# A change to a kernel

A Trainium2 kernel in raw Bass. Each change is traced through the code before it is run; then its result is given, and at the end why.

## The inputs

From the reference program:

~~~python
D_MODEL = 2048
BATCH = 1
SEQ = 256
DEPTH = 2
CHUNK = 64
N_MIXERS = 2
Q_BLOCK = 128
MLA_HEADS = 16
QK_NOPE = 128
QK_ROPE = 64
V_HEAD = 128
Q_LORA = 512
KV_LORA = 512
ROPE_THETA = 10000.0
MLA_QK = QK_NOPE + QK_ROPE
MLA_WIDTH = MLA_HEADS * V_HEAD
MLA_IN = Q_LORA + KV_LORA + QK_ROPE + MLA_WIDTH
ML_HEADS = 8
ML_QK = 128
ML_V = 256
ML_QK_WIDTH = ML_HEADS * ML_QK
ML_WIDTH = ML_HEADS * ML_V
CONV_W = 4
ML_IN = 2 * ML_QK_WIDTH + 2 * ML_WIDTH + 2 * ML_HEADS + ML_WIDTH
ALPHA = (2 * DEPTH) ** 0.25
BETA = (8 * DEPTH) ** -0.25
EPS = 1e-6
DEPTH_2 = 1
HEAD_DIM = 128
N_HEADS_A = D_MODEL // 256
N_KV_A = max(1, N_HEADS_A // 4)
N_HEADS_B = D_MODEL // 256
GRID_W = 64
NA_ROWS = 8
NA_COLS = 16
ROPE_AXIS_DIM = HEAD_DIM // 2
D_FF = -(-(8 * D_MODEL) // (3 * 256)) * 256
NORM_EPS = 1e-6
D_IN = sum(IN_SPLITS)
_drawn_inputs = setup_inputs
def setup_inputs(seed=0):
    out = dict(first_inputs(seed))
    for name, value in second_inputs(seed + 1).items():
        if name != "x":
            out[name + "_2"] = value
    return out
def setup_inputs(seed=0):
    import zlib
    import numpy as np
    out = dict(_drawn_inputs(seed))
    spreads = {}
    factors = {'mla_q_norm': 8.0,
     'mla_kv_norm': 8.0,
     'ml_conv_b': 8.0,
     'ml_head_norm': 8.0,
     'b_ada_2': 3.21,
     'norm1_w_2': 8.0,
     'q_norm_w_2': 8.0,
     'k_norm_w_2': 8.0,
     'nat_rpb_2': 8.0,
     'norm2_w_2': 3.644}
    for name, (base, spread) in spreads.items():
        noise = np.random.default_rng([zlib.crc32(name.encode()), seed]).standard_normal(out[name].shape)
        drawn = base * np.exp(spread * noise) if base else spread * noise
        out[name] = __import__('jax').numpy.asarray(drawn.astype(out[name].dtype))
    for name, factor in factors.items():
        out[name] = (out[name] * factor).astype(out[name].dtype)
    return out
~~~

## The kernel

This version passes the check below. Parts that the changes do not touch are left out, as marked.

~~~python
from contextlib import ExitStack
import concourse.bass as bass
from concourse import mybir
import numpy as np
ALU = mybir.AluOpType
ACT = mybir.ActivationFunctionType
AX_X = mybir.AxisListType.X
F32 = mybir.dt.float32
F32R = mybir.dt.float32r
I32 = mybir.dt.int32
P = 128
SEQ = 256
TOK = SEQ // P
D = 2048
KD = D // P
COLS = 1024
HALF = 512
RING = 4
# ... lines 19 to 26 left out
N_A, N_KV, HD = 8, 2, 128
GRID_W, NA_COLS, REL_R, REL_C = 64, 16, 6, 31
HD_SCALE = float(HD) ** -0.5
D_FF = 5632
KF = D_FF // P
FFN_PASSES = D_FF // HALF
# ... lines 33 to 55 left out
B_KB = B_QB + 16
B_VB = B_KB + 16
B_MERGE = B_VB + 16
B_WO = B_MERGE + 96
B_FFN = B_WO + 32
B_DOWN = B_FFN + 16 * FFN_PASSES
TURN_PLAN = (
    "c:dve z0:act kr:act krt@0:act z1@1:act cT:split8 krT:act qn0@1:act qn1:act qr:act kn0:dve kn1:act qrT:dve "
# ... lines 64 to 73 stand in the diff
SPLIT_BASE = {}
_total = {"act": 0, "dve": 0, "split": 0, "taps": 0, "product": 0}
_group, _last = 1, {0: None, 1: None}
for _entry in TURN_PLAN:
    _name, _who = _entry.split(":")
    _name, _, _at = _name.partition("@")
# ... lines 80 to 85 left out
    FREED[_name] = (_kind, _total[_kind])
# ... lines 87 to 103 left out
ADA_BESIDE = {"z0": 16, "z1": 16, "mo0": 16, "mo1": 16, "mlq": 4, "mlk": 12, "mv0": 14, "mv1": 20, "mo_0": 18,
              "mo_1": 18, "mz0": 6, "mz1": 6, "lo0": 16, "lo1": 14,
              "qa": 16, "kb": 8, "vb": 16, "ga0": 12, "ga1": 12, "gb0": 12, "gb1": 12, "oa0": 4, "ob0": 4, "oa1": 4,
# ... lines 107 to 112 stand in the diff
N_UNITS = sum(ADA_BESIDE.values()) // KD
def two_block_kernel(nc, positions, x, xT, pack, const, gate_b, qk_norm, rpbT, mla_w_in, mla_w_qb, mla_w_kvb,
                     mla_w_out, ml_w_in, ml_w_out, ln_w, ln_b, w_ada, b_ada, w_in, w_oa, w_ob, w_out, w_gate, w_up,
# ... lines 116 to 118 left out
    with ExitStack() as ctx:
        def at(name, kb, shape, dt=F32):
            return nc.alloc_sbuf_tensor_at(name, shape, dt, offset=BASE + int(kb * K))
        def sem(name):
            return ctx.enter_context(nc.semaphore(name))
        raw = at("raw", 0, [P, RING, COLS])
        hi = at("hi", 16, [P, RING, COLS], F32R)
        lo = at("lo", 32, [P, RING, COLS], F32R)
        XH = at("XH", 48, [P, KD, SEQ], F32R)
        XL = at("XL", 64, [P, KD, SEQ], F32R)
        X = at("X", 80, [P, TOK, D])
# ... lines 130 to 164 left out
        qa_tok = at("qa_tok", 128, [P, TOK, N_A, HD])
        yaL = at("yaL", 128, [P, N_A, SEQ], F32R)
        g_row = at("g_row", 136, [P, D])
        qaT = at("qaT", 144, [P, N_A, SEQ])
        yaH = at("yaH", 144, [P, N_A, SEQ], F32R)
        qbT = at("qbT", 152, [P, N_A, SEQ])
        ybH = at("ybH", 152, [P, N_A, SEQ], F32R)
# ... lines 172 to 185 stand in the diff
        xsq = at("xsq", 64, [P, 2 * TOK, COLS])
        g2_row = at("g2_row", 96, [P, D])
        final_row = at("final_row", 56, [P, D])
        tmp = at("tmp", 200, [P, COLS])
        ident = at("ident", 204, [P, P])
# ... lines 191 to 202 left out
        nmax2 = at("nmax2", 206.96875, [P, 32])
        rsum2 = at("rsum2", 207.09375, [P, 32])
        rinv2 = at("rinv2", 207.21875, [P, 32])
# ... lines 206 to 237 left out
        ps = ctx.enter_context(nc.psum_tensor("ps", [P, 8 * HALF], F32))
        w_landed = [sem(f"w_landed{i}") for i in range(RING)]
        hi_ready, lo_ready = sem("hi_ready"), sem("lo_ready")
        block_done = sem("block_done")
        tiles_turned = sem("tiles_turned")
        turn_done = sem("turn_done")
        tile_split = sem("tile_split")
        taps_done = sem("taps_done")
        product_done = sem("product_done")
        freed_sem = {"act": sem("act_freed"), "dve": sem("dve_freed"), "split": tile_split, "taps": taps_done,
                     "product": product_done}
        ada_landed = [sem(f"ada_landed{i}") for i in range(RING)]
        ada_used = sem("ada_used")
        acc_zero = sem("acc_zero")
        bias_landed = [sem(f"bias_landed{i}") for i in range(4)]
        s_dve, s_act = sem("s_dve"), sem("s_act")
        events = {}
        def ev(name):
            if name not in events:
                events[name] = sem("e_" + name)
            return events[name]
# ... lines 259 to 267 stand in the diff
            o = PACK[name][0] + k
            return pk[:, o:o + 1]
        def complete(name):
            if name in BANKS_BEFORE:
                return tiles_turned, BANKS_BEFORE[name] + 4
            return (block_done, LAST_BLOCK[name]) if name in LAST_BLOCK else (turn_done, TURN_COUNT[name])
        def grp(name):
            return GROUP[name] * 4 * HALF
        def T(name, tok, w=COLS):
            g = grp(name) + tok * 2 * HALF
            return ps[:, g:g + w]
        def landed(n, j):
            two = max(0, min(n + 1, B_DOWN) - B_FFN)
            two = (two + RING - 1 - j) // RING if two > 0 else 0
            return 16 * (n // RING + 1 + two)
        def acc_part(u):
            vec, part = u // 4, (u % 4) * HALF
# ... lines 285 to 287 left out
        flat = "p a b -> p (a b)"
# ... lines 289 to 292 left out
        def _(sp):
            def rows(w, k):
                return w[bass.ds(k * P, P), :] if not isinstance(k, int) else w[k * P:(k + 1) * P, :]
            def stream(n0, nb, source):
                first = 0
                if n0 == 0:
                    for j in range(RING):
                        dst, src = source(j, j)
# ... lines 301 to 303 left out
                    first = 1
                with sp.Fori(first, nb // RING) as g:
                    for j in range(RING):
                        dst, src = source(RING * g + j, j)
# ... lines 308 to 373 left out
        def _(pool):
# ... lines 375 to 426 left out
            pool.wait_ge(*complete("gates"))
# ... lines 428 to 441 left out
            for part in range(2):
                load("rel", rel[64 * part:64 * part + 31, :, :], rpbT[:, :, 5:11])
                load("rel", rel[64 * part + 32:64 * part + 63, :, :], rpbT[:, :, 4:10])
            ada_units(11, 12)
# ... lines 446 to 454 stand in the diff
        def _(act):
            own = [0]
            def link(ins):
                own[0] += 1
                ins.then_inc(s_act, 1)
                act.wait_ge(s_act, own[0])
            def hi_block(n, j, count):
                act.wait_ge(w_landed[j], count)
                if not isinstance(n, int) or n >= RING:
                    act.wait_ge(block_done, n - RING + 1)
                nc.scalar.copy(hi[:, j, :], raw[:, j, :]).then_inc(hi_ready, 1)
            def first4(n0):
                for j in range(RING):
                    hi_block(n0 + j, j, landed(n0 + j, j))
            def first3(n0):
                for j in range(RING - 1):
                    hi_block(n0 + j, j, landed(n0 + j, j))
            def fourth(n0):
                hi_block(n0 + 3, 3, landed(n0 + 3, 3))
            def rest(n0, nb, g0=1):
                c0 = landed(n0, 0)
                with act.Fori(g0, nb // RING) as g:
                    for j in range(RING):
                        hi_block(RING * g + (n0 + j), j, 16 * g + c0)
            def rest_blocks(n0, b0, b1, before=lambda b: None):
                for b in range(b0, b1):
                    before(b)
                    hi_block(n0 + b, b % RING, landed(n0 + b, b % RING))
# ... lines 483 to 487 left out
            def each_tok(name, dst, func=None, scale=1.0, width=COLS, src=lambda ap: ap):
                turn(name)
                for tok in range(TOK):
                    if func is not None:
                        ins = nc.scalar.activation(dst(tok), src(T(name, tok, width)), func)
                    elif scale != 1.0:
                        ins = nc.scalar.mul(dst(tok), src(T(name, tok, width)), scale)
                    else:
                        ins = nc.scalar.copy(dst(tok), src(T(name, tok, width)))
                ins.then_inc(freed_sem["act"], 1)
            def whole(name, dst, scale=1.0, width=4 * HALF):
                g = turn(name)
                src = ps[:, g:g + width]
                (nc.scalar.mul(dst, src, scale) if scale != 1.0 else nc.scalar.copy(dst, src)) \
                    .then_inc(freed_sem["act"], 1)
# ... lines 503 to 516 left out
            def half_squares(q, event, scratch, toks=range(TOK)):
                for tok in toks:
                    act.wait_ge(ev(event), 2 * q + tok + 1)
                    nc.scalar.activation(scratch(tok, q), X[:, tok, q * COLS:(q + 1) * COLS], ACT.Square,
                                         accum_out=ss[:, 2 * q + tok:2 * q + tok + 1]).then_inc(ev("x_squares"), 1)
# ... lines 522 to 524 left out
                nc.scalar.mul(h_norm[:, 0, :], X[:, 0, :], ry[:, 0:1]).then_inc(ev("h_normed"), 1)
            def attention(S, units, pr, prT, nm, rs, keys, H):
                for i in range(units + 6):
# ... lines 528 to 534 stand in the diff
                        nc.scalar.copy(prT[:, u % 2, 0:nk], ps[:, b:b + nk]).then_inc(S["copied"], 1)
                    if i < units:
                        u = i
                        nk = keys(u)
# ... lines 539 to 550 stand in the diff
                if q == 0:
                    first4(B_C)
            act.wait_ge(ev("pack"), 16)
# ... lines 554 to 560 left out
            for i in range(4):
                if i >= 2:
                    act.wait_ge(ev("c_squares"), i - 1)
                nc.scalar.activation(tmp[:, (i % 2) * HALF:(i % 2 + 1) * HALF], ps[:, g + i * HALF:g + (i + 1) * HALF],
                                     ACT.Square, accum_out=ss[:, i:i + 1]).then_inc(ev("c_squares"), 1)
            act.wait_ge(ev("small1"), 16)
            nc.scalar.copy(small_hi[:, :, :], small_raw[:, :, :]).then_inc(ev("small_hi"), 1)
# ... lines 568 to 570 left out
            act.wait_ge(*complete("kr"))
            nc.scalar.copy(krf[:, :], ps[0:ROPE, grp("kr"):grp("kr") + SEQ]).then_inc(freed_sem["act"], 1)
# ... lines 573 to 694 left out
            for name, kc0, kc1 in (("biasa", 0, 40), ("biasb", 40, GRID_W)):
# ... lines 696 to 701 left out
                ins.then_inc(freed_sem["act"], 1)
# ... lines 703 to 705 left out
            act.wait_ge(freed_sem["dve"], FREED["ada1"][1])
# ... lines 707 to 715 left out
            each_tok("kva", lambda t: kva_tok[:, t].rearrange(flat), width=HALF)
            rest(B_QB, 16)
            first4(B_KB)
            whole("qb", qbT[:, :, :].rearrange(flat), HD_SCALE)
# ... lines 720 to 740 stand in the diff
            first4(B_WO)
            for name in ("mTa", "mTb"):
                g = grp(name)
# ... lines 744 to 762 left out
            act.wait_ge(freed_sem["dve"], FREED["ada2"][1])
# ... lines 764 to 798 left out
        def _(dve):
# ... lines 800 to 806 left out
            def link(ins):
                after(mark(ins))
            def lo_block(n, j):
                dve.wait_ge(hi_ready, n + 1)
                nc.vector.tensor_tensor(lo[:, j, :], raw[:, j, :], hi[:, j, :].bitcast(F32), ALU.subtract) \
                  .then_inc(lo_ready, 1)
            def ada_block(u, k):
                acc, init = acc_part(u)
                m = 16 * u + k
                if k == 0:
                    dve.wait_ge(bias_landed[init], 16)
                else:
                    dve.wait_ge(ada_used, m)
                dve.wait_ge(ada_landed[m % RING], 16 * (m // RING + 1))
                nc.vector.scalar_tensor_tensor(out=acc, in0=ada_raw[:, m % RING, :], scalar=c_act[:, k:k + 1], in1=acc,
                                               op0=ALU.mult, op1=ALU.add).then_inc(ada_used, 1)
            def first4(n0):
                for j in range(RING):
                    lo_block(n0 + j, j)
            def first3(n0):
                for j in range(RING - 1):
                    lo_block(n0 + j, j)
            def rest(n0, nb, name=None, hooks=(), g0=1):
                if name not in ADA_BESIDE and not hooks:
                    with dve.Fori(g0, nb // RING) as g:
                        for j in range(RING):
                            lo_block(RING * g + (n0 + j), j)
                    return
                rest_blocks(n0, RING, nb, nb, name, hooks)
            def rest_blocks(n0, b0, b1, nb, name=None, hooks=(), before=lambda b: None, beside=None):
                name, start = beside or (name, 0)
                nb -= start
                count = ADA_BESIDE.get(name, 0)
                for b in range(b0, b1):
                    before(b)
                    lo_block(n0 + b, b % RING)
                    done = b - start - RING
                    for m in range(count * done // (nb - RING), count * (done + 1) // (nb - RING)):
                        ada_block((ADA_FIRST[name] + m) // KD, (ADA_FIRST[name] + m) % KD)
                    if done < len(hooks):
                        hooks[done]()
# ... lines 848 to 891 left out
            def last_residual(name, tok):
                if tok == 0:
                    dve.wait_ge(ev(name + "_half"), 1)
# ... lines 895 to 901 left out
                else:
                    free(ins)
                    dve.wait_ge(freed_sem["dve"], FREED[name][1])
# ... lines 905 to 909 left out
            def split_operand(part, event, n0):
                for k, n in ((0, 1), (1, 1), (2, 2), (4, 2), (6, 2)) if part == 0 else ((k, 2) for k in range(8, 16, 2)):
# ... lines 912 to 917 left out
                    nc.vector.tensor_tensor(l, src, h.bitcast(F32), ALU.subtract).then_inc(tile_split, 1)
            def attention(S, units, nm, rs, ri, yt, keys, prepare, gate, H, L):
                inverse = {}
                for i in range(units + 6):
# ... lines 922 to 928 stand in the diff
                          .then_inc(S["maxed"], 1)
                    if 1 <= i <= units:
                        u = i - 1
                        dve.wait_ge(S["exped"], u + 1)
                        mark(nc.vector.reciprocal(ri[:, u:u + 1], rs[:, u:u + 1]))
# ... lines 934 to 940 stand in the diff
                            dve.wait_ge(S["backed"], (u - 4) // 2 + 1)
                        if gate is None:
# ... lines 943 to 947 left out
                                                                 op1=ALU.mult)
                        ins.then_inc(S["scaled"], 1)
# ... lines 950 to 956 stand in the diff
            nc.vector.memset(ones[:, :], 1.0).then_inc(ev("ones"), 1)
            for q in range(4):
                dve.wait_ge(ev("x_hi"), q + 1)
                nc.vector.tensor_tensor(XL[:, 4 * q:4 * q + 4, :], xT_raw[:, 4 * q:4 * q + 4, :],
                                        XH[:, 4 * q:4 * q + 4, :].bitcast(F32), ALU.subtract).then_inc(ev("x_lo"), 1)
# ... lines 962 to 1304 left out
            def rope_heads(x, heads, tok, event):
# ... lines 1306 to 1318 left out
                def sums():
                    mark(nc.vector.tensor_tensor(x0, t[0], t[1], ALU.subtract))
                    nc.vector.tensor_tensor(x1, t[2], t[3], ALU.add).then_inc(ev(event), 1)
# ... lines 1322 to 1324 left out
            def wait_tables():
                dve.wait_ge(ev("tables2"), 64)
                dve.wait_ge(freed_sem["act"], FREED["qa"][1])
            def wait_kva():
                dve.wait_ge(freed_sem["act"], FREED["kva"][1])
# ... lines 1330 to 1335 left out
            rest(B_QB, 16, "qb", [wait_tables] + steps[0:10])
# ... lines 1337 to 1340 left out
            def add_window(c0, c1):
                def do():
                    if c0 == 0:
                        dve.wait_ge(ev("window"), 16)
                        dve.wait_ge(freed_sem["act"], FREED["biasb"][1])
                    v = na_bias[:, c0:c1].rearrange("p c h i -> p c (h i)")
                    mark(nc.vector.tensor_tensor(
# ... lines 1348 to 1371 stand in the diff
                for tok in range(TOK):
                    if tok == 0:
# ... lines 1374 to 1381 stand in the diff
                first3(n0) if n == 3 else first4(n0)
                turn(name)
                q = n // 2
# ... lines 1385 to 1391 stand in the diff
                free(ins)
                if n == 1:
# ... lines 1394 to 1408 left out
            def gated_token(name, q, tok, row, event):
# ... lines 1410 to 1413 left out
                else:
                    free(ins)
                    dve.wait_ge(freed_sem["dve"], FREED[name][1])
                nc.vector.tensor_tensor(xs, xs, tmp[:, :], ALU.add).then_inc(ev(event), 1)
# ... lines 1418 to 1451 left out
            for p in range(FFN_PASSES):
                n0 = B_FFN + 16 * (p + 1)
                nb = 16 if p < FFN_PASSES - 1 else KF
# ... lines 1455 to 1485 left out
        def _(pe):
            mm = nc.tensor.matmul
            def start(name):
                if LAST_IN_GROUP[name] is not None:
                    kind, n = FREED[LAST_IN_GROUP[name]]
                    pe.wait_ge(freed_sem[kind], n)
# ... lines 1492 to 1518 stand in the diff
                    for b in range(b1 - RING, b1):
# ... lines 1520 to 1533 stand in the diff
                        o = g + m * SEQ
                        ins = mm(ps[:, o:o + SEQ], w[:, j, m * P:(m + 1) * P], x(k),
                                 start=first and lead and m % 2 == 0, stop=last and w is lo, skip_group_check=True)
                ins.then_inc(block_done, 1)
            def feature_major(name, n0, nb, H, L, need=None, blocks=None):
                b0, b1 = blocks or (0, RING)
                g = start(name) if b0 == 0 else grp(name)
                for b in range(b0, b1):
                    pe.wait_ge(lo_ready, n0 + b + 1)
# ... lines 1543 to 1545 left out
                if nb > RING and blocks is None:
                    with pe.Fori(1, nb // RING) as gg:
                        for j in range(RING):
                            pe.wait_ge(lo_ready, RING * gg + (n0 + j + 1))
# ... lines 1550 to 1560 left out
            def transposes(name, tiles, waits={}):
                g = start(name)
                for n, (o, src) in enumerate(tiles):
                    if n in waits:
                        pe.wait_ge(*waits[n])
                    ins = nc.tensor.transpose(ps[0:src.shape[1], g + o:g + o + P], src, ident[:, :])
                    if name in BANKS_BEFORE and n % 4 == 3:
                        ins.then_inc(tiles_turned, 1)
                if name not in BANKS_BEFORE:
                    done(ins)
# ... lines 1571 to 1582 left out
            def operand_tiles(src, k0):
                return [(k * SEQ + tok * P, src[:, tok, (k0 + k) * P:(k0 + k + 1) * P])
                        for k in range(8) for tok in range(TOK)]
            def attention(S, units, pr, prT, yt, keys, operands, values):
                for i in range(units + 6):
# ... lines 1588 to 1594 stand in the diff
                        for n, (q, kk) in enumerate(ops):
                            ins = mm(ps[:, b:b + nk], q, kk, start=(n == 0), stop=(n == len(ops) - 1),
                                     skip_group_check=True)
# ... lines 1598 to 1604 stand in the diff
                        for t in range(keys(u) // P):
                            ins = nc.tensor.transpose(ps[:, b + t * P:b + (t + 1) * P], pr[:, u % 3, t * P:(t + 1) * P],
                                                      ident[:, :])
# ... lines 1608 to 1614 stand in the diff
                        n = keys(u) // P
                        for t in range(n):
                            ins = mm(ps[:, b:b + P], prT[:, u % 2, t * P:(t + 1) * P], values(u, t), start=(t == 0),
                                     stop=(t == n - 1), skip_group_check=True)
                        ins.then_inc(S["summed"], 1)
                    if i >= 6 and i % 2 == 0:
                        h = (i - 6) // 2
                        pe.wait_ge(S["scaled"], 2 * h + 2)
# ... lines 1623 to 1629 stand in the diff
            token_major("c", B_C, 16, XH, XL, lambda k: (ev("x_lo"), k // 4 + 1))
            token_major("z0", B_Z, 16, XH, XL)
            small_linear("kr", ROPE, 1)
            g = start("krt")
            pe.wait_ge(ev("ident"), 16)
            pe.wait_ge(freed_sem["act"], FREED["kr"][1])
# ... lines 1636 to 1654 left out
            pe.wait_ge(freed_sem["act"], FREED["v0"][1])
            def mla_operands(u):
                h, blk = u // 2, u % 2
                r0 = (h % 2) * ROPE
                t, nk = slice(blk * P, (blk + 1) * P), P * (1 + blk)
# ... lines 1660 to 1742 left out
            def ada_row(name, units):
                g = start(name)
                pe.wait_ge(ada_used, 16 * units)
                for n in range(4):
                    ins = mm(ps[:, g + n * HALF:g + (n + 1) * HALF], ones[:, :], acc_g[:, n * HALF:(n + 1) * HALF],
                             start=True, stop=True, skip_group_check=True)
                done(ins)
            pe.wait_ge(ev("toep_r"), 1)
            pe.wait_ge(ev("rel_parts"), 1)
            for name, kc0, kc1 in (("biasa", 0, 40), ("biasb", 40, GRID_W)):
                g = start(name)
                for kc in range(kc0, kc1):
                    o = g + (kc - kc0) // 10 * HALF + (kc - kc0) % 10 * N_A * REL_R
                    c0 = GRID_W - 1 - kc
# ... lines 1757 to 1763 left out
            h_tiles = chunks_ready("hTa")
            token_major("qa", B_QA, 16, XH, XL, h_tiles, blocks=(0, 5))
            pe.wait_ge(ev("h_normed"), 3)
            transposes("hTb", operand_tiles(h_norm, 8))
            token_major("qa", B_QA, 16, XH, XL, h_tiles, blocks=(5, 16))
# ... lines 1769 to 1801 stand in the diff
            ada_columns("ada2", 20, lambda: (start("h2Ta"), turn_first("h2Ta", h_norm, h2_ready, first_token)))
            turn_first("h2Ta", h_norm, h2_ready, second_token)
# ... lines 1804 to 1814 left out
            h2_tiles = chunks_ready("h2Ta")
            token_major("ffn0", B_FFN, 16, XH, XL, h2_tiles, blocks=(0, 5))
            pe.wait_ge(ev("h_normed"), 6)
            transposes("h2Tb", operand_tiles(h_norm, 8))
            token_major("ffn0", B_FFN, 16, XH, XL, h2_tiles, blocks=(5, 16))
# ... lines 1820 to 1846 left out
    tok = np.arange(SEQ)
# ... lines 1848 to 1888 left out
~~~

## The check

Each version is built for the chip and then run in the instruction-level simulator with its race detector on. The run must end, and the outputs must be finite and agree with the reference within bounds. A version can fail by a data race, a semaphore race, a deadlock, NaN or inf, wrong values, a read of memory that it has not written, or a refusal by the build. The simulator fills memory that was never written with NaN and refuses most reads of bytes that still belong to an earlier tile. The race detector takes semaphore waits and drains, with what follows from them, as order. Queue order serves between TensorE's matmuls and transposes, except in the row-tile case below; on another engine it does not order a compute instruction's write after an earlier compute instruction's read, whatever the distance. It also counts as data races, when nothing orders them, two engines on one PSUM bank and 32-partition quadrant, reads included; two matmuls from different row tiles of one tiling mode into one bank and quadrant; and two Pool instructions in which different Q7 cores both read or both write the same 16 partitions, the cores being counted from each operand's start partition. A wait on an engine's compute instruction covers its earlier compute instructions. Most reads of SBUF or PSUM bytes last written under another tensor's name are refused, padding included.

## Change 1, to the kernel above

~~~diff
--- before.py
+++ after.py
@@ -64,10 +64,10 @@
     "v0:act v1:act mo0@1:dve mo1:dve "
     "x1Ta@1:split5 mlq:taps8 x1Tb:split4 mlk@1:taps8 mv0:act gates:dve mv1@1:act mo_0:act mo_1:act mz0:act mz1@0:act "
     "yTa:split8 lo0:dve yTb:split8 lo1@1:dve "
-    "biasa:act biasb:act ada1:dve hTa@1:split5 qa:act hTb:split4 kva@1:act qb:act kb:act vb:act g1:act qaT:act kaT:act "
-    "ga0@0:act ga1:act gb0:act gb1:act oa0:dve ob0:dve oa1:dve ob1:dve mTa:split4 wo0:dve mTb:split4 wo1@0:dve "
-    "ada2@1:dve h2Ta:split5 ffn0:product1 h2Tb@0:split4 ffn1@0:product1").split() \
-    + [f"ffn{i}:product1" for i in range(2, FFN_PASSES)] + ["down0:dve", "g2:act", "down1@1:dve"]
+    "biasa:act biasb:act ada1:dve hTa@1:split5 qa:act hTb:split4 kva@1:act qb:act kb:act vb:act g1:act qaT@1:act kaT@1:act "
+    "ga0@1:act ga1@1:act gb0@1:act gb1:act oa0:dve ob0:dve oa1:dve ob1:dve mTa:split4 wo0:dve mTb:split4 wo1@1:dve "
+    "ada2@0:dve h2Ta:split5 ffn0:product1 h2Tb@1:split4 ffn1@1:product1").split() \
+    + [f"ffn{i}:product1" for i in range(2, FFN_PASSES)] + ["down0:dve", "g2:act", "down1@0:dve"]
 GROUP = {}
 LAST_IN_GROUP = {}
 FREED = {}
@@ -107,6 +107,17 @@
               "ob1": 4, "wo0": 12, "wo1": 12}
 for _p in range(1, 9):
     ADA_BESIDE[f"ffn{_p}"] = 8
+CASTS = {}
+for _slot in range(48):
+    _q, _r = divmod(_slot, 16)
+    if (_q < 2 and _r in (12, 13)) or (_q > 0 and _r in (0, 1)):
+        CASTS[_slot] = ()
+    elif (_q < 2 and _r in (14, 15)) or (_q > 0 and _r in (2, 3)):
+        _b = 16 * (_q + (_r > 3)) + (2 * (_r - 14) if _r > 3 else 2 * _r)
+        CASTS[_slot] = (_b, _b + 1)
+    else:
+        CASTS[_slot] = (_slot + 4,)
+assert [_b for _s in range(48) for _b in CASTS[_s]] == list(range(4, 52))
 ADA_FIRST = {}
 for _name, _n in ADA_BESIDE.items():
     ADA_FIRST[_name] = sum(ADA_BESIDE[_m] for _m in ADA_FIRST)
@@ -172,14 +183,13 @@
         kbT = at("kbT", 160, [P, N_A, SEQ])
         ybL = at("ybL", 160, [P, N_A, SEQ], F32R)
         vb_tok = at("vb_tok", 168, [P, TOK, N_A * HD])
-        sig_a = at("sig_a", 168, [P, TOK, D])
-        sig_b = at("sig_b", 184, [P, TOK, D])
+        sig_a = [at("sig_a0", 104, [P, TOK, COLS]), at("sig_a1", 168, [P, TOK, COLS])]
+        sig_b = [at("sig_b0", 176, [P, TOK, COLS]), at("sig_b1", 184, [P, TOK, COLS])]
         kva_tok = at("kva_tok", 176, [P, TOK, 4, HD])
         kaT = at("kaT", 180, [P, N_KV, SEQ])
         na_bias = at("na_bias", 182, [P, GRID_W, N_A, REL_R])
         prob2 = at("prob2", 194, [P, 3, SEQ])
         probT2 = at("probT2", 197, [P, 2, SEQ])
-        y_tok2 = at("y_tok2", 199, [P, 4, P])
         merged = sig_a
         FH = at("FH", 112, [P, KF, SEQ], F32R)
         FL = at("FL", 156, [P, KF, SEQ], F32R)
@@ -259,9 +269,16 @@
         def att_sems(tag):
             return {n: sem(f"{tag}_{n}") for n in ("scored", "maxed", "exped", "turned", "copied", "summed", "scaled",
                                                    "backed", "hi", "lo")}
-        A1, A3 = att_sems("mla"), att_sems("blk")
-        def bank(S, n):
-            return ((n + 4) % 8 if S is A1 else n) * HALF
+        A1 = att_sems("mla")
+        A3 = {n: sem(f"blk_{n}") for n in ("scored", "maxed", "exped", "normed", "turned", "copied", "summed", "hi",
+                                           "lo")}
+        def bank(n):
+            return (n + 4) % 8 * HALF
+        def score_slot(u):
+            return u % 2 * HALF
+        turn_slot, value_slot = 2 * HALF, 3 * HALF
+        def blk_head(h):
+            return (ybH, ybL, h) if h < N_A else (yaH, yaL, h - N_A)
         M2 = {n: sem(f"ml_{n}") for n in ("prep", "prepc", "st", "bc", "arg", "exp", "w", "pv", "h", "sq", "y",
                                           "hi")}
         def col(name, k):
@@ -446,9 +463,10 @@
             pool.wait_ge(*complete("ada1"))
             init_acc(2, acc_s[:, :, :].rearrange(flat), 3 * D, 2 * D, 3)
             ada_units(12, 15)
-            pool.wait_ge(*complete("g1"))
+            ada_units(15, 20)
+            pool.wait_ge(*complete("mTa"))
             init_acc(3, acc_g[:, :], 5 * D, D, 4)
-            ada_units(15, N_UNITS)
+            ada_units(20, N_UNITS)
             pool.wait_ge(*complete("ffn10"))
             load("final_row", *bcast(final_row[:, :], final_w))
         @block.scalar
@@ -528,7 +546,7 @@
                     if 2 <= i < units + 2:
                         u = i - 2
                         nk = keys(u)
-                        b = bank(S, 3 + u % 2)
+                        b = bank(3 + u % 2)
                         act.wait_ge(S["turned"], u + 1)
                         if u >= 2:
                             act.wait_ge(S["summed"], u - 1)
@@ -539,12 +557,12 @@
                         act.wait_ge(S["maxed"], u + 1)
                         if u >= 3:
                             act.wait_ge(S["turned"], u - 2)
-                        nc.scalar.activation(pr[:, u % 3, 0:nk], ps[:, bank(S, u % 3):bank(S, u % 3) + nk], ACT.Exp,
+                        nc.scalar.activation(pr[:, u % 3, 0:nk], ps[:, bank(u % 3):bank(u % 3) + nk], ACT.Exp,
                                              bias=nm[:, u:u + 1], accum_out=rs[:, u:u + 1]).then_inc(S["exped"], 1)
                     if i >= 6 and i % 2 == 0:
                         h = (i - 6) // 2
                         act.wait_ge(S["backed"], h + 1)
-                        nc.scalar.copy(H(h), ps[:, bank(S, 7):bank(S, 7) + SEQ]).then_inc(S["hi"], 1)
+                        nc.scalar.copy(H(h), ps[:, bank(7):bank(7) + SEQ]).then_inc(S["hi"], 1)
             for q in range(4):
                 act.wait_ge(ev(f"xT{q}"), 16)
                 nc.scalar.copy(XH[:, 4 * q:4 * q + 4, :], xT_raw[:, 4 * q:4 * q + 4, :]).then_inc(ev("x_hi"), 1)
@@ -720,21 +738,60 @@
             rest(B_KB, 16)
             first4(B_VB)
             whole("kb", kbT[:, :, :].rearrange(flat))
-            rest(B_VB, 16)
+            def turned_before(b):
+                if b == 11:
+                    whole("g1", g_row[:, :])
+                if b == 13:
+                    whole("qaT", qaT[:, :, :].rearrange(flat), HD_SCALE)
+                if b == 15:
+                    whole("kaT", kaT[:, :, :].rearrange(flat), width=2 * SEQ)
+            rest_blocks(B_VB, 4, 16, turned_before)
             first3(B_MERGE)
             each_tok("vb", lambda t: vb_tok[:, t, :])
-            whole("g1", g_row[:, :])
-            whole("qaT", qaT[:, :, :].rearrange(flat), HD_SCALE)
-            whole("kaT", kaT[:, :, :].rearrange(flat), width=2 * SEQ)
-            attention(A3, 32, prob2, probT2, nmax2, rsum2, lambda u: SEQ,
-                      lambda h: yaH[:, h, :] if h < N_A else ybH[:, h - N_A, :])
             fourth(B_MERGE)
-            rest(B_MERGE, 16)
-            for n, (name, sig) in enumerate((("ga0", sig_a), ("ga1", sig_a), ("gb0", sig_b), ("gb1", sig_b))):
-                first4(B_MERGE + 16 * (n + 1))
-                c0 = n % 2 * COLS
-                each_tok(name, lambda t: sig[:, t, c0:c0 + COLS], ACT.Sigmoid)
-                rest(B_MERGE + 16 * (n + 1), 16 if n < 3 else 8)
+            def blk_step(i):
+                if i < 32:
+                    act.wait_ge(A3["maxed"], i + 1)
+                    if i >= 3:
+                        act.wait_ge(A3["turned"], i - 2)
+                    o = score_slot(i)
+                    nc.scalar.activation(prob2[:, i % 3, :], ps[:, o:o + SEQ], ACT.Exp, bias=nmax2[:, i:i + 1],
+                                         accum_out=rsum2[:, i:i + 1]).then_inc(A3["exped"], 1)
+                if i >= 3 and i % 2 and i < 34:
+                    h = (i - 3) // 2
+                    act.wait_ge(A3["turned"], 2 * h + 2)
+                    if h:
+                        act.wait_ge(A3["summed"], h)
+                    nc.scalar.copy(probT2[:, :, :].rearrange(flat), ps[:, turn_slot:turn_slot + HALF]) \
+                      .then_inc(A3["copied"], 1)
+                if i >= 4 and i % 2 == 0:
+                    h = (i - 4) // 2
+                    H, _, hh = blk_head(h)
+                    act.wait_ge(A3["summed"], h + 1)
+                    nc.scalar.copy(H[:, hh, :], ps[:, value_slot:value_slot + SEQ]).then_inc(A3["hi"], 1)
+            def gate_half(name, tok, dst):
+                if tok == 0:
+                    act.wait_ge(ev(name + "_half"), 1)
+                    nc.scalar.activation(dst[:, 0, :], T(name, 0), ACT.Sigmoid).then_inc(ev(name + "_freed0"), 1)
+                else:
+                    act.wait_ge(*complete(name))
+                    nc.scalar.activation(dst[:, 1, :], T(name, 1), ACT.Sigmoid).then_inc(freed_sem["act"], 1)
+            for slot in range(48):
+                for b in CASTS[slot]:
+                    hi_block(B_MERGE + b, b % RING, landed(B_MERGE + b, b % RING))
+                if slot < 36:
+                    blk_step(slot)
+                if slot in (14, 16):
+                    gate_half("ga0", (slot - 14) // 2, sig_a[0])
+                if slot in (30, 32):
+                    act.wait_ge(A3["summed"], N_A)
+                    gate_half("ga1", (slot - 30) // 2, sig_a[1])
+            act.wait_ge(A3["lo"], 2 * N_A)
+            each_tok("gb0", lambda t: sig_b[0][:, t, :], ACT.Sigmoid)
+            rest(B_MERGE + 48, 16)
+            first4(B_MERGE + 64)
+            each_tok("gb1", lambda t: sig_b[1][:, t, :], ACT.Sigmoid)
+            rest(B_MERGE + 64, 8)
             for n in range(3):
                 first4(B_MERGE + 72 + 8 * n)
                 rest(B_MERGE + 72 + 8 * n, 8)
@@ -922,7 +979,7 @@
                     if i < units:
                         u = i
                         nk = keys(u)
-                        b = bank(S, u % 3)
+                        b = bank(u % 3)
                         dve.wait_ge(S["scored"], u + 1)
                         prepare(u, b, nk)
                         nc.vector.tensor_reduce(nm[:, u:u + 1], ps[:, b:b + nk], AX_X, ALU.max, negate=True) \
@@ -934,7 +991,7 @@
                         inverse[u] = own[0]
                     if 4 <= i < units + 4:
                         u = i - 4
-                        b = bank(S, 5 + u % 2)
+                        b = bank(5 + u % 2)
                         after(inverse[u])
                         dve.wait_ge(S["summed"], u + 1)
                         if u >= 4:
@@ -950,7 +1007,7 @@
                     if i >= 7 and i % 2 == 1:
                         h = (i - 7) // 2
                         dve.wait_ge(S["hi"], h + 1)
-                        nc.vector.tensor_tensor(L(h), ps[:, bank(S, 7):bank(S, 7) + SEQ], H(h).bitcast(F32),
+                        nc.vector.tensor_tensor(L(h), ps[:, bank(7):bank(7) + SEQ], H(h).bitcast(F32),
                                                 ALU.subtract) \
                           .then_inc(S["lo"], 1)
             skip = lambda: None
@@ -1348,24 +1405,43 @@
                         v, v, window[:, c0:c1].unsqueeze(2).broadcast_to([P, c1 - c0, N_A * REL_R]), ALU.add))
                 return do
             rest(B_VB, 16, "vb", steps[22:] + [add_window(16 * i, 16 * i + 16) for i in range(4)])
-            first3(B_MERGE)
+            first4(B_MERGE)
             after(own[0])
-            dve.wait_ge(ev("qk_roped"), 4)
-            def add_bias(u, b, nk):
-                if u >= 16:
-                    h, blk = (u - 16) // 2, u % 2
-                    i0 = 2 - 2 * blk
-                    v = ps[:, b:b + SEQ].rearrange("p (r c) -> p r c", r=4)
-                    link(nc.vector.tensor_tensor(v, v, na_bias[:, :, h, i0:i0 + 4].rearrange("p c r -> p r c"),
-                                                 ALU.add))
-            attention(A3, 32, nmax2, rsum2, rinv2, y_tok2, lambda u: SEQ, add_bias, None,
-                      lambda h: yaH[:, h, :] if h < N_A else ybH[:, h - N_A, :],
-                      lambda h: yaL[:, h, :] if h < N_A else ybL[:, h - N_A, :])
-            lo_block(B_MERGE + 3, 3)
-            rest(B_MERGE, 16, "ga0")
-            for n, name in enumerate(("ga1", "gb0", "gb1")):
-                first4(B_MERGE + 16 * (n + 1))
-                rest(B_MERGE + 16 * (n + 1), 16, name)
+            def add_bias(u, b):
+                h, blk = u // 2, u % 2
+                i0 = 2 - 2 * blk
+                v = ps[:, b:b + SEQ].rearrange("p (r c) -> p r c", r=4)
+                link(nc.vector.tensor_tensor(v, v, na_bias[:, :, h, i0:i0 + 4].rearrange("p c r -> p r c"), ALU.add))
+            def blk_maximum(i):
+                if i >= 5 and i % 2:
+                    h = (i - 5) // 2
+                    H, L, hh = blk_head(h)
+                    dve.wait_ge(A3["hi"], h + 1)
+                    nc.vector.tensor_tensor(L[:, hh, :], ps[:, value_slot:value_slot + SEQ],
+                                            H[:, hh, :].bitcast(F32), ALU.subtract).then_inc(A3["lo"], 1)
+                if i < 32:
+                    o = score_slot(i)
+                    dve.wait_ge(A3["scored"], i + 1)
+                    if i < 16:
+                        add_bias(i, o)
+                    nc.vector.tensor_reduce(nmax2[:, i:i + 1], ps[:, o:o + SEQ], AX_X, ALU.max, negate=True) \
+                      .then_inc(A3["maxed"], 1)
+            def blk_divide(i):
+                if i < 32:
+                    dve.wait_ge(A3["exped"], i + 1)
+                    link(nc.vector.reciprocal(rinv2[:, i:i + 1], rsum2[:, i:i + 1]))
+                    nc.vector.tensor_scalar(prob2[:, i % 3, :], prob2[:, i % 3, :], rinv2[:, i:i + 1], None,
+                                            ALU.mult).then_inc(A3["normed"], 1)
+            for slot in range(48):
+                name, r = ("ga0", "ga1", "gb0")[slot // 16], slot % 16
+                if slot < 36:
+                    blk_maximum(slot)
+                for b in CASTS[slot]:
+                    lo_block(B_MERGE + b, b % RING)
+                for m in range(ADA_BESIDE[name] * r // 16, ADA_BESIDE[name] * (r + 1) // 16):
+                    ada_block((ADA_FIRST[name] + m) // KD, (ADA_FIRST[name] + m) % KD)
+                blk_divide(slot)
+            rest(B_MERGE + 48, 16, "gb1")
             first4(B_MERGE + 64)
             rest(B_MERGE + 64, 8, "oa0")
             def merge_columns(name, q, first_tok):
@@ -1374,8 +1450,8 @@
                         after(first_tok)
                     else:
                         dve.wait_ge(freed_sem["dve"], FREED[name][1])
-                    m = merged[:, tok, q * COLS:(q + 1) * COLS]
-                    nc.vector.tensor_tensor(m, m, sig_b[:, tok, q * COLS:(q + 1) * COLS], ALU.add) \
+                    m = merged[q][:, tok, :]
+                    nc.vector.tensor_tensor(m, m, sig_b[q][:, tok, :], ALU.add) \
                       .then_inc(ev("merged"), 1)
             for n, name in enumerate(("oa0", "ob0", "oa1", "ob1")):
                 n0 = B_MERGE + 72 + 8 * n
@@ -1385,7 +1461,7 @@
                 sig = (sig_a, sig_b)[n % 2]
                 dve.wait_ge(freed_sem["act"], FREED[("ga", "gb")[n % 2] + str(q)][1])
                 for tok in range(TOK):
-                    v = sig[:, tok, q * COLS:(q + 1) * COLS]
+                    v = sig[q][:, tok, :]
                     ins = nc.vector.tensor_tensor(v, v, T(name, tok), ALU.mult)
                     if tok == 0:
                         first_tok = mark(ins)
@@ -1492,27 +1568,27 @@
                 return grp(name)
             def done(ins):
                 ins.then_inc(turn_done, 1)
+            def token_part(g, n_rows, H, L, b, tok, per_block=1, sub=0, cs=None):
+                k = b * per_block + sub
+                xh, xl = (m[:, k, tok * P:(tok + 1) * P] for m in (H, L))
+                for x, w, first in ((xh, hi, k == 0), (xh, lo, False), (xl, hi, False)):
+                    for c in cs or range(COLS // per_block // HALF):
+                        o = g + (2 * tok + c) * HALF
+                        c0 = (sub + c) * HALF
+                        ins = mm(ps[:, o:o + HALF], x, w[:, b % RING, c0:c0 + HALF], start=first,
+                                 stop=(k == n_rows - 1 and x is xl), skip_group_check=True)
+                return ins
             def token_major(name, n0, nb, H, L, need=None, width=COLS, per_block=1, blocks=None,
                             then=lambda b: None, half_done=False):
                 b0, b1 = blocks or (0, nb)
                 g = start(name) if b0 == 0 else grp(name)
-                def part(b, sub, tok, cs=None):
-                    k = b * per_block + sub
-                    xh, xl = (m[:, k, tok * P:(tok + 1) * P] for m in (H, L))
-                    for x, w, first in ((xh, hi, k == 0), (xh, lo, False), (xl, hi, False)):
-                        for c in cs or range(COLS // per_block // HALF):
-                            o = g + (2 * tok + c) * HALF
-                            c0 = (sub + c) * HALF
-                            ins = mm(ps[:, o:o + HALF], x, w[:, b % RING, c0:c0 + HALF], start=first,
-                                     stop=(k == nb * per_block - 1 and x is xl), skip_group_check=True)
-                    return ins
                 for b in range(b0, b1 - RING if half_done else b1):
                     pe.wait_ge(lo_ready, n0 + b + 1)
                     for sub in range(per_block):
                         if need is not None:
                             pe.wait_ge(*need(b * per_block + sub))
                         for tok in range(TOK):
-                            ins = part(b, sub, tok)
+                            ins = token_part(g, nb * per_block, H, L, b, tok, per_block, sub)
                     ins.then_inc(block_done, 1)
                     then(b)
                 if half_done:
@@ -1520,14 +1596,15 @@
                         pe.wait_ge(lo_ready, n0 + b + 1)
                         if need is not None:
                             pe.wait_ge(*need(b))
-                        ins = part(b, 0, 0)
+                        ins = token_part(g, nb, H, L, b, 0)
                     ins.then_inc(ev(name + "_half"), 1)
                     if half_done == "quarters":
                         for b in range(b1 - RING, b1):
-                            ins = part(b, 0, 1, (0,))
+                            ins = token_part(g, nb, H, L, b, 1, cs=(0,))
                         ins.then_inc(ev(name + "_three"), 1)
                     for b in range(b1 - RING, b1):
-                        part(b, 0, 1, (1,) if half_done == "quarters" else None).then_inc(block_done, 1)
+                        token_part(g, nb, H, L, b, 1, cs=(1,) if half_done == "quarters" else None) \
+                            .then_inc(block_done, 1)
             def feature_block(g, k, j, H, L, first, last):
                 for m in range(8):
                     for w, x, lead in ((hi, H, True), (hi, L, False), (lo, H, False)):
@@ -1588,7 +1665,7 @@
                     if i < units:
                         u = i
                         nk = keys(u)
-                        b = bank(S, u % 3)
+                        b = bank(u % 3)
                         if u >= 3:
                             pe.wait_ge(S["exped"], u - 2)
                         ops = operands(u)
@@ -1598,7 +1675,7 @@
                         ins.then_inc(S["scored"], 1)
                     if 2 <= i < units + 2:
                         u = i - 2
-                        b = bank(S, 3 + u % 2)
+                        b = bank(3 + u % 2)
                         pe.wait_ge(S["exped"], u + 1)
                         if u >= 2:
                             pe.wait_ge(S["copied"], u - 1)
@@ -1608,7 +1685,7 @@
                         ins.then_inc(S["turned"], 1)
                     if 3 <= i < units + 3:
                         u = i - 3
-                        b = bank(S, 5 + u % 2)
+                        b = bank(5 + u % 2)
                         pe.wait_ge(S["copied"], u + 1)
                         if u >= 2:
                             pe.wait_ge(S["scaled"], u - 1)
@@ -1623,7 +1700,7 @@
                         if h >= 1:
                             pe.wait_ge(S["lo"], h)
                         for tok in range(TOK):
-                            ins = nc.tensor.transpose(ps[:, bank(S, 7) + tok * P:bank(S, 7) + (tok + 1) * P],
+                            ins = nc.tensor.transpose(ps[:, bank(7) + tok * P:bank(7) + (tok + 1) * P],
                                                       yt[:, (2 * h + tok) % 4, :], ident[:, :])
                         ins.then_inc(S["backed"], 1)
             pe.wait_ge(ev("ones"), 1)
@@ -1769,33 +1846,90 @@
             token_major("kva", B_KVA, 8, XH, XL, per_block=2)
             feature_major("qb", B_QB, 16, XH, XL)
             feature_major("kb", B_KB, 16, XH, XL)
-            token_major("vb", B_VB, 16, XH, XL)
-            pe.wait_ge(ev("qk_roped"), 4)
-            ada_row("g1", 12)
-            transposes("qaT", [(h * SEQ + tok * P, qa_tok[:, tok, h, :]) for h in range(N_A) for tok in range(TOK)])
-            transposes("kaT", [(h * SEQ + tok * P, kva_tok[:, tok, h, :]) for h in range(N_KV) for tok in range(TOK)])
-            pe.wait_ge(freed_sem["act"], FREED["kaT"][1])
-            def blk_operands(u):
-                h, blk = (u % 16) // 2, u % 2
-                t = slice(blk * P, (blk + 1) * P)
-                if u < 16:
-                    return [(qaT[:, h, t], kaT[:, h // (N_A // N_KV), :])]
-                return [(qbT[:, h, t], kbT[:, h, :])]
-            def blk_values(u, t):
-                h = (u % 16) // 2
-                return kva_tok[:, t, N_KV + h // (N_A // N_KV), :] if u < 16 else vb_tok[:, t, h * HD:(h + 1) * HD]
-            attention(A3, 32, prob2, probT2, y_tok2, lambda u: SEQ, blk_operands, blk_values)
-            pe.wait_ge(A3["lo"], 16)
-            for n, name in enumerate(("ga0", "ga1", "gb0", "gb1")):
-                token_major(name, B_MERGE + 16 * n, 16, XH, XL)
+            def vb_after(b):
+                if b == 6:
+                    ada_row("g1", 12)
+                if b == 9:
+                    pe.wait_ge(ev("qk_roped"), 2)
+                    transposes("qaT", [(h * SEQ + tok * P, qa_tok[:, tok, h, :]) for h in range(N_A)
+                                       for tok in range(TOK)])
+                if b == 11:
+                    pe.wait_ge(ev("qk_roped"), 4)
+                    transposes("kaT", [(h * SEQ + tok * P, kva_tok[:, tok, h, :]) for h in range(N_KV)
+                                       for tok in range(TOK)])
+            token_major("vb", B_VB, 16, XH, XL, then=vb_after)
+            def blk_step(i):
+                if i == 0:
+                    pe.wait_ge(freed_sem["act"], FREED["vb"][1])
+                if i < 32:
+                    h, t = (i % 16) // 2, slice(i % 2 * P, (i % 2 + 1) * P)
+                    q, k = (qbT[:, h, t], kbT[:, h, :]) if i < 16 else (qaT[:, h, t], kaT[:, h // (N_A // N_KV), :])
+                    if i >= 2:
+                        pe.wait_ge(A3["exped"], i - 1)
+                    o = score_slot(i)
+                    mm(ps[:, o:o + SEQ], q, k, start=True, stop=True, skip_group_check=True).then_inc(A3["scored"], 1)
+                if i >= 4 and i % 2 == 0:
+                    h = (i - 4) // 2
+                    pe.wait_ge(A3["copied"], h + 1)
+                    if h >= 1:
+                        pe.wait_ge(A3["lo"], h)
+                    o = value_slot
+                    for t in range(TOK):
+                        v = vb_tok[:, t, h * HD:(h + 1) * HD] if h < N_A \
+                            else kva_tok[:, t, N_KV + (h - N_A) // (N_A // N_KV), :]
+                        ins = mm(ps[:, o:o + SEQ], v, probT2[:, t, :], start=(t == 0), stop=(t == TOK - 1),
+                                 skip_group_check=True)
+                    ins.then_inc(A3["summed"], 1)
+                if 2 <= i < 34:
+                    u = i - 2
+                    pe.wait_ge(A3["normed"], u + 1)
+                    if u >= 2 and u % 2 == 0:
+                        pe.wait_ge(A3["copied"], u // 2)
+                    for t in range(TOK):
+                        o = turn_slot + t * SEQ + u % 2 * P
+                        ins = nc.tensor.transpose(ps[:, o:o + P], prob2[:, u % 3, t * P:(t + 1) * P], ident[:, :])
+                    ins.then_inc(A3["turned"], 1)
+            def gate_slot(slot):
+                q, r = divmod(slot, 16)
+                name, n0 = ("ga0", "ga1", "gb0")[q], B_MERGE + 16 * q
+                g = grp(name)
+                if not ((q < 2 and r >= 12) or (q > 0 and r < 4)):
+                    pe.wait_ge(lo_ready, n0 + r + 1)
+                    for tok in range(TOK):
+                        ins = token_part(g, 16, XH, XL, r, tok)
+                    ins.then_inc(block_done, 1)
+                    return
+                base = 12 if r >= 12 else 0
+                tok, pair = divmod(r - base, 2)
+                for b in (base + 2 * pair, base + 2 * pair + 1):
+                    if tok == 0:
+                        pe.wait_ge(lo_ready, n0 + b + 1)
+                    if b == 0:
+                        last = ("ga0", "ga1")[q - 1]
+                        if tok == 0:
+                            pe.wait_ge(ev(last + "_freed0"), 1)
+                        else:
+                            pe.wait_ge(freed_sem["act"], FREED[last][1])
+                    ins = token_part(g, 16, XH, XL, b, tok)
+                    if tok:
+                        ins.then_inc(block_done, 1)
+                    elif b == 15:
+                        ins.then_inc(ev(name + "_half"), 1)
+            start("ga0")
+            for slot in range(48):
+                gate_slot(slot)
+                if slot < 36:
+                    blk_step(slot)
+            pe.wait_ge(A3["lo"], 2 * N_A)
+            token_major("gb1", B_MERGE + 48, 16, XH, XL)
             for n, name in enumerate(("oa0", "ob0", "oa1", "ob1")):
                 token_major(name, B_MERGE + 64 + 8 * n, 8, *((yaH, yaL) if n % 2 == 0 else (ybH, ybL)))
             pe.wait_ge(ev("merged"), 2)
-            transposes("mTa", operand_tiles(merged, 0))
+            transposes("mTa", operand_tiles(merged[0], 0))
             m_tiles = lambda k: (tile_split, SPLIT_BASE["mTa"] + k // 2 + 1)
             token_major("wo0", B_WO, 16, XH, XL, m_tiles, blocks=(0, 5))
             pe.wait_ge(ev("merged"), 4)
-            transposes("mTb", operand_tiles(merged, 8))
+            transposes("mTb", operand_tiles(merged[1], 0))
             token_major("wo0", B_WO, 16, XH, XL, m_tiles, blocks=(5, 16))
             token_major("wo1", B_WO + 16, 16, XH, XL, half_done=True)
             h2_ready = [(ev("h_normed"), 4), (ev("h_normed"), 5)]
~~~

### Trace

1. The hunks in order.
- TURN_PLAN: qaT, kaT, ga0, ga1, gb0 pinned to PSUM group 1; wo1, ada2, h2Tb, ffn1 and down1 change group.
- CASTS: a table of 48 slots naming the hi/lo ring blocks 4..51.
- Buffers: sig_a is split to 104 and 168, sig_b to 176 and 184; y_tok2 is removed.
- Semaphores: A3 gets `normed`, loses `scaled`/`backed`; bank(n), score_slot, turn_slot, value_slot, blk_head.
- Pool: units 15..19 load before the acc_g init, which now waits for mTa.
- ScalarE: g1, qaT and kaT are copied inside the vb block loop; the block attention is interleaved with ga0..gb0.
- VectorE: the same interleaving, with normalisation before the transpose; merge indices change.
- TensorE: token_part is factored out; vb_after, blk_step and gate_slot are new; mTa/mTb read merged[0]/merged[1].

2. Groups. The lines that pick a default group are left out. `_group, _last = 1, {0: None, 1: None}` and the uses of `@` point to alternation: kva@1, qb 0, kb 1, vb 0, g1 1, qaT 1, kaT 1, ga0 1, ga1 1, gb0 1, gb1 0, oa0 1, ob0 0. g1 runs while vb is still accumulating, so the two have to differ, and they do. The attention slots 0..3 lie in group 0, the gates ga0, ga1 and gb0 in group 1. The tail flips consistently: ffn10 0, down0 1, g2 0, down1 0.

3. CASTS. Slots 0..11 give 4..15; 12 and 13 nothing; 14 and 15 give 16..19; 16 and 17 nothing; 18 and 19 give 20..23; 20..27 give 24..31; 30 and 31 give 32..35; 34 and 35 give 36..39; 36..47 give 40..51. The assert holds. At slot 14 ScalarE casts 16 and 17, needing block_done for 12 and 13; TensorE gives both in gate_slot(14), r = 14, tok 1, pair 0. At slot 18 it casts 20 and 21, needing 16 and 17, given in gate_slot(18). The ring closes.

4. Early g1. `ada_row("g1", 12)` waits for ada_used 192. ADA_BESIDE through lo1 sums to 64+16+34+36+12+30 = 192, so the count is there before vb. Its `start` waits for kb's release, and ScalarE issues `whole("kb", ...)` before the vb loop. This one closes.

5. Is acc_g safe with sig_a0 at 104..112? The lines that place acc_g are left out. The move of `init_acc(3, acc_g...)` behind complete("mTa"), the last reader of merged[0], fits an alias there. Units needed through wo1 are (192+128)/16 = 20, which `ada_units(15, 20)` supplies, so Pool is not short before ffn1.

6. Release counts on act_freed. FREED is cumulative in plan order: `FREED[_name] = (_kind, _total[_kind])`. The relevant order is "kb:act vb:act g1:act qaT@1:act kaT@1:act". With kb at n-1: vb = n, g1 = n+1, qaT = n+2, kaT = n+3. Each is one increment, since `whole` and `each_tok` each increment freed_sem["act"] once.

7. What order does ScalarE really increment in? It issues `rest_blocks(B_VB, 4, 16, turned_before)`, then `first3(B_MERGE)`, then `each_tok("vb", ...)`. turned_before does g1 at b = 11, qaT at b = 13, kaT at b = 15. So the real values are: g1 copy gives n, qaT copy n+1, kaT copy n+2, vb copy n+3. Plan order and issue order disagree.

8. Who waits on these? TensorE runs vb with `then=vb_after`.
- b = 6: g1 starts on kb's n-1, which is met.
- b = 9: qk_roped 2, then `transposes("qaT", ...)`, whose first line is `g = start(name)`. start does `kind, n = FREED[LAST_IN_GROUP[name]]` and `pe.wait_ge(freed_sem[kind], n)`. The previous member of group 1 is g1, so the wait is for n+1.

9. Can act_freed reach n+1 there? After the g1 copy at b = 11 it is n. ScalarE goes on with hi blocks 11 and 12. Block 12 needs vb block 9 finished; TensorE incremented block_done for block 9 before calling then(9), so that passes. At b = 13 ScalarE calls `whole("qaT", ...)`, whose `turn` waits for qaT's completion. That completion comes from the qaT transposes, which stand behind the wait for n+1.

10. Could another increment supply the missing one? Between kb and qaT the printed ScalarE code has only the g1 copy on act_freed. The vb release comes later on the same queue, and needs all 16 vb blocks complete, while TensorE stands after block 9. Other engines increment their own semaphores. In the earlier code vb was copied first, then g1, qaT and kaT, so issue order matched the plan. The cycle is TensorE (needs n+1) to ScalarE (needs qaT turned) to TensorE, on every schedule.

11. Does the group guess matter? If g1 were in group 0, qaT's predecessor in group 1 would be kb and this wait would pass, but g1's own `start` would wait for vb's release. The alternation in step 2 puts g1 in group 1. The cycle rests on that reading.

12. Remaining waits, briefly. blk_step(0) waits for vb = n, which is weak under the real order, but `start("ga0")` waits for kaT's n+3 first, which covers all four copies. ga1's blocks wait for ga0_freed0 and then ga0's release; ScalarE gives both at slots 14 and 16, before TensorE's slots 16 and 18 need them. gb1 enters group 0 only after A3["lo"] 16; TensorE has by then waited for normed 32 and copied 16.

13. Aliases in attention. ybH[h] replaces qbT[h] and ybL[h] replaces kbT[h], both after summed h+1, which covers head h's scores. yaH follows qaT the same way. sig_a1 over vb_tok waits for summed 8, and sig_b0 over kva_tok, kaT and na_bias waits for lo 16. g_row at 136..144 is written earlier than before; its former tenants are in left-out lines.

14. Values. Pairs of units turn into probT2 as [key tile][query block], and v times probT2 gives the head already feature-major. The bias now applies to i < 16, which are the qbT heads, with h = u // 2. No wrong value is seen.

15. Weighing. The certain fault, given g1 in group 1, is the qaT start waiting for n+1 on act_freed, which only ScalarE's later qaT copy could supply. It comes before any attention code. The early g_row write is only a possible race, from lines left out. The forecast is a deadlock in the vb phase.

Verdict before the run: it deadlocks (chance of passing: 6 in 100).

### Result

The version deadlocked.

~~~text
DeadlockException: Deadlock detected!
simulate(): machine quiescent with 42 timeline(s) still parked — deadlock:
  core 0 I-16239: parked on SemWait { wait: SyncWait { sync_type: semaphore, id: 112, ant_name: Some("act_freed"), wait_mode: sem_ge_imm, wait_value: Some(25), wait_reg: None }, receive_overhead_ns: 29 }
  core 0 I-162
~~~

## Trying a fix

Steps 6 to 10 found it. Counting TURN_PLAN through `vb:act g1:act` gives kb 23, vb 24, g1 25, so `act_freed` >= 25 is step 8's wait in qaT's `start`; ScalarE has reached only 24. The message is cut after this entry. The plan must list vb last, keeping both PSUM groups.

~~~diff
--- before.py
+++ after.py
@@ -65,5 +65,5 @@
     "x1Ta@1:split5 mlq:taps8 x1Tb:split4 mlk@1:taps8 mv0:act gates:dve mv1@1:act mo_0:act mo_1:act mz0:act mz1@0:act "
     "yTa:split8 lo0:dve yTb:split8 lo1@1:dve "
-    "biasa:act biasb:act ada1:dve hTa@1:split5 qa:act hTb:split4 kva@1:act qb:act kb:act vb:act g1:act qaT@1:act kaT@1:act "
+    "biasa:act biasb:act ada1:dve hTa@1:split5 qa:act hTb:split4 kva@1:act qb:act kb:act g1@1:act qaT@1:act kaT@1:act vb@0:act "
     "ga0@1:act ga1@1:act gb0@1:act gb1:act oa0:dve ob0:dve oa1:dve ob1:dve mTa:split4 wo0:dve mTb:split4 wo1@1:dve "
     "ada2@0:dve h2Ta:split5 ffn0:product1 h2Tb@1:split4 ffn1@1:product1").split() \
~~~

The counts become g1 24, qaT 25, kaT 26 and vb 27, which is ScalarE's order. qaT's start then passes after the g1 copy, and `blk_step(0)` truly waits for vb's copy. The pins keep g1 beside vb in group 1. The gates' counts from 28 stay. The remaining risk is the earlier writes of `g_row` and `qaT`, whose former tenants stand in left-out lines, and any left-out table that depends on plan order. Chance of passing: 70 in 100.

The patched version passed the check.

The pass confirms that numbering the releases in issue order cures the fault, with the early copies and both groups kept; the patched version was not run on a chip. "The plan must list vb last" holds only among these four, only with the early copies kept, and only if the plan is to match ScalarE's issue order: moving the g1, qaT and kaT work behind vb on TensorE and ScalarE alike would also agree with the old plan, but would give up that interleaving. Moving only ScalarE's copies would still hang, since vb's blocks after 9 stand behind qaT's `start`, which waits for the g1 copy. "keep g1 beside vb in group 1" misleads: `vb@0` puts vb in group 0.

## Why change 1 failed

The deciding rule comes from the code: `FREED` numbers each release by its place in `TURN_PLAN`, so a wait on that cumulative count stands for the named release only where the increments that really make up the count are those that the plan lists up to that release. Before the change `each_tok("vb", ...)` came ahead of the three `whole` copies, as in the plan. A chip would hang too, as the Trainium skill's page "Debugging Trainium Hangs" names an unsatisfiable set of semaphore waits as a cause (not run).

The trace in hindsight. Steps 6 to 10 decided it. Step 9 is false in "Block 12 needs vb block 9 finished": `act.wait_ge(block_done, n - RING + 1)` makes block 12 need block 8. Block 13 needs block 9, and the cycle is unchanged. Steps 2 and 11 read the default groups from left-out lines; the reported wait bears out g1 as qaT's predecessor in group 1. The possible g_row race of steps 13 and 15 rests on left-out lines; the repair leaves that early write in place and the patched version passes, so the simulator saw no fault there.

To carry over. When copies that release PSUM through one cumulative semaphore move ahead of another on their engine, compare the new issue order with the plan that numbers the releases. Count what the semaphore really holds at each wait on it, in `start` and elsewhere.
